# A change to a kernel

A Trainium2 kernel in Tile. Each change is traced through the code before it is run; then its result is given, and at the end why.

## The inputs

From the reference program:

~~~python
D_MODEL = 1024
BATCH = 1
SEQ = 256
DEPTH = 2
HEAD_DIM = 64
ROT_DIM = HEAD_DIM // 4
ROPE_THETA = 500000.0
QBLK = 128
DILATED_GROUPS = ((128, 1), (512, 4), (2048, 16))
A_HEADS_PER_GROUP = 2
A_HEADS = A_HEADS_PER_GROUP * len(DILATED_GROUPS)
B_HEADS = 4
IDX_HEADS = 4
IDX_DIM = 64
DSA_TOPK = 256
C_HEADS = 4
D_HEADS = 4
N_BRANCH = 4
D_FF = 2816
LN_EPS = 1e-5
DEEPNORM_ALPHA = (2 * DEPTH) ** 0.25
DEEPNORM_BETA = (8 * DEPTH) ** -0.25
A_QKV_W = 3 * A_HEADS * HEAD_DIM
B_QKV_W = 3 * B_HEADS * HEAD_DIM
IDX_Q_W = IDX_HEADS * IDX_DIM
IDX_K_W = IDX_DIM
IDX_W_W = IDX_HEADS
C_QKV_W = 3 * C_HEADS * HEAD_DIM
D_QKV_W = 3 * D_HEADS * HEAD_DIM
FG_W = D_HEADS
GATE_W = N_BRANCH * D_MODEL
OFF_B = A_QKV_W
OFF_IQ = OFF_B + B_QKV_W
OFF_IK = OFF_IQ + IDX_Q_W
OFF_IW = OFF_IK + IDX_K_W
OFF_C = OFF_IW + IDX_W_W
OFF_D = OFF_C + C_QKV_W
OFF_FG = OFF_D + D_QKV_W
OFF_GATE = OFF_FG + FG_W
N_IN = OFF_GATE + GATE_W
F32 = jnp.float32
~~~

The reference program's inputs, by name, type and shape:

~~~text
x: float32 [1, 256, 1024]
c: float32 [1, 1024]
ada_w: float32 [2, 1024, 9216]
ada_b: float32 [2, 9216]
ln_g: float32 [2, 3, 1024]
ln_b: float32 [2, 3, 1024]
ffn_w_in: float32 [2, 2, 1024, 5632]
ffn_w_out: float32 [2, 2, 2816, 1024]
mix_w_in: float32 [2, 1024, 7880]
mix_b_gate: float32 [2, 4096]
mix_b_forget: float32 [2, 4]
mix_w_branch: float32 [2, 896, 1024]
mix_w_out: float32 [2, 1024, 1024]
~~~

## The kernel

This version passes the check below. Parts that the changes do not touch are left out, as marked.

~~~python
import math
from contextlib import ExitStack
import numpy as np
import concourse.bass as bass
import concourse.tile as tile
from concourse import mybir
# ... lines 7 to 12 stand in the diff
D = 1024
T = 256
DEPTH = 2
DFF = 2816
NF = DFF // 128
KT = D // 128
HD = 64
ROT = 16
THETA = 500000.0
# ... lines 22 to 29 stand in the diff
CQ, CK, CV = C0, C0 + 256, C0 + 512
# ... lines 31 to 46 stand in the diff
    c[:, C_ID:C_ID + 128] = np.eye(128)
    c[:, C_ONE:C_ONE + 128] = 1.0
    c[:, C_Q:C_Q + 128] = 0.25
    c[:, C_SUF:C_SUF + 128] = (i[:, None] >= i[None, :])
    c[:, C_FOX:C_FOX + 128] = -(i[:, None] <= i[None, :]).astype(np.float32)
    c[:, C_FOX + 128:C_FOX + 256] = -1.0
    half = ROT // 2
    inv = np.float32(THETA) ** (-(np.arange(half, dtype=np.float32) * np.float32(2.0 / ROT)))
    ang = np.arange(T, dtype=np.float32)[:, None] * inv[None, :].astype(np.float32)
    cos, sin = np.cos(ang.astype(np.float64)).T, np.sin(ang.astype(np.float64)).T
    ct, st = np.ones((128, T)), np.zeros((128, T))
    for b in (0, 64):
        ct[b:b + 8], ct[b + 8:b + 16] = cos, cos
# ... lines 60 to 79 stand in the diff
    wp = ctx.enter_context(tc.tile_pool(name="wp", bufs=3))
    ap_ = ctx.enter_context(tc.tile_pool(name="ap", bufs=2))
    sp = ctx.enter_context(tc.tile_pool(name="sp", bufs=2))
    mp = ctx.enter_context(tc.tile_pool(name="mp", bufs=1))
    pacc = ctx.enter_context(tc.tile_pool(name="pacc", bufs=4, space=PSUM))
    pmm = ctx.enter_context(tc.tile_pool(name="pmm", bufs=2, space=PSUM))
    ptp = ctx.enter_context(tc.tile_pool(name="ptp", bufs=2, space=PSUM))
    def acc_bank():
        return pacc.tile([P, 512], F32, tag="acc", name="acc")
    def mm_bank():
# ... lines 90 to 134 stand in the diff
            return hi[:, off:off + w], lo[:, off:off + w]
        return get
    def split_mm(ps, w, xh, xl, start, stop, w_stationary=True):
        wh, wl = w
        if w_stationary:
            nc.tensor.matmul(ps, lhsT=wh, rhs=xh, start=start, stop=False)
            nc.tensor.matmul(ps, lhsT=wh, rhs=xl, start=False, stop=False)
            nc.tensor.matmul(ps, lhsT=wl, rhs=xh, start=False, stop=stop)
        else:
# ... lines 144 to 211 stand in the diff
    def next_mod(i, nxt):
        st = mods[nxt]
        gd = ap_.tile([P, KT], F32, tag="gd", bufs=2, name="gd")
        bd = ap_.tile([P, KT], F32, tag="bd", bufs=2, name="bd")
        nc.vector.tensor_mul(gd, gcol_sb[:, i], st["scale"])
        nc.vector.tensor_mul(bd, bcol_sb[:, i], st["scale"])
        nc.vector.tensor_add(bd, bd, st["shift"])
        return gd, bd
    def residual(t, rt, accs, G, g, b, u, gdbd, final):
        r = rt[:, t]
        st6 = sp.tile([P, 2, 6], F32, tag="st6", name="st6")
        for h in range(2):
            hs = slice(h * 512, (h + 1) * 512)
            nc.vector.tensor_tensor(r[:, hs], accs[h], G[:, hs], op=ALU.mult)
            nc.vector.scalar_tensor_tensor(r[:, hs], xt[t][:, hs], ALPHA, r[:, hs], op0=ALU.mult, op1=ALU.add)
            nc.vector.bn_stats(st6[:, h], r[:, hs])
        mv = sp.tile([P, 2], F32, tag="mvar", name="mvar")
        nc.vector.bn_aggr(mv, st6)
# ... lines 230 to 263 stand in the diff
        def hidden(f):
            w = load(w_in[fi, f].rearrange("p a b -> p (a b)"), 2048)
            ps = mm_bank()
            for g in range(2):
# ... lines 268 to 278 stand in the diff
            nc.vector.tensor_sub(hl, h, hh.bitcast(F32))
            hs_[f] = (hh, hl)
        def wo(j):
# ... lines 282 to 319 stand in the diff
        def proj(src, n):
            w = load(src.rearrange("p a b -> p (a b)"), KT * n * 128)
            ps = mm_bank()
            for j in range(n):
                for kt in range(KT):
                    split_mm(ps[:, j * 256:(j + 1) * 256], w(kt * n * 128 + j * 128, 128),
                             uh[:, kt, :], ul[:, kt, :], kt == 0, kt == KT - 1)
            return [ps[:, j * 256:(j + 1) * 256] for j in range(n)]
# ... lines 328 to 335 stand in the diff
            nc.gpsimd.tensor_tensor(q, q, t3, op=ALU.add)
            return q
        def plain(ps, scale, name):
            q = mp.tile([P, T], F32, tag="qk", bufs=QB, name=name)
            nc.scalar.activation(q, ps, AF.Copy, scale=scale)
            return q
        V = mp.tile([P, 2, 1152], F32, tag="V", bufs=1, name="V")
        wf = mp.tile([P, 2, 8], F32, tag="wf", bufs=1, name="wf")
        def vproj(srcs, width, cols, extra=0):
            pss = [mm_bank() for _ in range(2)]
            for hf in range(2):
                w = load(srcs[hf].rearrange("p a b -> p (a b)"), 4 * width)
                for t in range(2):
                    for k in range(4):
                        kt = hf * 4 + k
                        split_mm(pss[t][:, :width], w(k * width, width), uh[:, kt, t * 128:(t + 1) * 128],
                                 ul[:, kt, t * 128:(t + 1) * 128], kt == 0, kt == KT - 1, w_stationary=False)
            for t in range(2):
                if extra:
                    nc.scalar.copy(wf[:, t], pss[t][:, :extra])
                nc.scalar.copy(V[:, t, cols:cols + width - extra], pss[t][:, extra:width])
        def vh(br, h, t):
            o = {"B": 0, "C": 256, "D": 512, "A": 768}[br] + h * 64
            return V[:, t, o:o + 64]
        def hd(tiles, h):
            return tiles[h // 2][64 * (h % 2):64 * (h % 2) + 64]
        def scores(ps, q, k, cols=(0, 128)):
            nc.tensor.matmul(ps[:, cols[0]:cols[0] + 128], lhsT=q[:, 0:128], rhs=k[:, 0:128], start=True, stop=True)
            nc.tensor.matmul(ps[:, cols[1]:cols[1] + 256], lhsT=q[:, 128:256], rhs=k, start=True, stop=True)
        def transposed(p0, p1):
            ps = tp_bank()
            nc.tensor.transpose(ps[:, 0:128], p0, ident)
# ... lines 368 to 389 stand in the diff
                init = 3.0e38
                for j, (ps, mask, c) in enumerate(lst):
                    m = mn[:, 2 * t + j:2 * t + j + 1]
                    nc.vector.tensor_tensor_reduce(s_out[:, c], ps, mask, 1.0, init, ALU.add, ALU.min, accum_out=m)
                    init = m
                nc.scalar.activation(s_out[:, cols], s_out[:, cols], AF.Exp, bias=init, scale=-1.0, accum_out=su[:, t:t + 1])
            nc.vector.reciprocal(su, su)
            for t, (lst, cols) in enumerate(parts):
                nc.vector.tensor_scalar(s_out[:, cols], s_out[:, cols], su[:, t:t + 1], None, op0=ALU.mult)
# ... lines 399 to 407 stand in the diff
        isc = mp.tile([P, 384], F32, tag="isc", bufs=1, name="isc")
        for h in range(4):
            ps = acc_bank()
            scores(ps, hd(iq, h), ik[64 * (h % 2):64 * (h % 2) + 64])
            rel = sp.tile([P, 384], F32, tag="p", bufs=3, name="rel")
            nc.scalar.activation(rel, ps[:, :384], AF.Relu)
            for t, c in enumerate((slice(0, 128), slice(128, 384))):
                w = wf[:, t, h:h + 1]
                if h == 0:
# ... lines 417 to 456 stand in the diff
                ps1 = acc_bank()
                ps2 = acc_bank()
                dst = [(ps1, 0), (ps1, 256), (ps2, 0)]
                for g in range(3):
                    q, k = hd(qa, g * 2 + h), hd(ka, g * 2 + h)
# ... lines 462 to 483 stand in the diff
        merged = mp.tile([P, KT, T], F32, tag="big8", bufs=3, name="merged")
        mh = ml = None
        tg = {}
        def gates(bi, prs):
# ... lines 488 to 494 stand in the diff
                tg[bi, pr] = t
        KO = {0: (0, 1), 1: (1, 2), 2: (3, 2), 3: (5, 2)}
        def branch(bi, last):
            b = BR_ORDER[bi]
            k0, nk = KO[b]
            src = mbrA[l] if b == 0 else mbr[l, b - 1]
            w = load(src.rearrange("p a b -> p (a b)"), nk * D)
            for pr in range(4):
# ... lines 503 to 512 left out
                else:
                    nc.vector.scalar_tensor_tensor(t, t, 1.0, ps, op0=ALU.add, op1=ALU.mult)
                    eng = nc.vector if last else nc.gpsimd
                    eng.tensor_tensor(mg, mg, t, op=ALU.add)
                if last:
# ... lines 518 to 520 left out
                    nc.vector.scalar_tensor_tensor(lslice, mg, 0.5, hslice.bitcast(F32), op0=ALU.mult, op1=ALU.subtract)
        gates(0, range(4))
        step()
        branch(0, False)
        zm = mp.tile([P, 2048], F32, tag="big8", bufs=3, name="zm")[:, :1544]
        e = mp.tile([P, 2048], F32, tag="big8", bufs=3, name="e")[:, :1544]
        for h in range(4):
            ps = acc_bank()
# ... lines 529 to 535 stand in the diff
        nc.scalar.activation(e, zm, AF.Abs)
        nc.scalar.activation(e, e, AF.Exp, scale=-1.0)
        nc.scalar.activation(e, e, AF.Ln, bias=1.0)
        nc.vector.scalar_tensor_tensor(e, zm, 0.0, e, op0=ALU.max, op1=ALU.add)
        lf = sp.tile([P, 8], F32, tag="lf", bufs=1, name="lf")
# ... lines 541 to 547 stand in the diff
                nc.tensor.matmul(ps[:, 0:256], lhsT=suf, rhs=m0, start=True, stop=False)
                nc.tensor.matmul(ps[:, 128:256], lhsT=ones, rhs=m1, start=False, stop=True)
                nc.tensor.matmul(ps[:, 256:384], lhsT=suf, rhs=m1, start=True, stop=True)
# ... lines 551 to 564 stand in the diff
                    nc.gpsimd.tensor_scalar(lb[:, t], ones, lf[:, 4 * t + h:4 * t + h + 1], None, op0=ALU.mult)
                ps = acc_bank()
                q, k = hd(dq, h), hd(dk, h)
                nc.tensor.matmul(ps[:, 0:128], lhsT=q[:, 0:128], rhs=k[:, 0:128], start=True, stop=False)
                nc.tensor.matmul(ps[:, 0:128], lhsT=lb[:, 0], rhs=fox[:, 0:128], start=False, stop=True)
# ... lines 570 to 577 stand in the diff
        branch(2, False)
        gates(3, range(4))
        while steps:
            step()
        mh = mp.tile([P, KT, T], F32R, tag="big8", bufs=3, name="mh")
        ml = mp.tile([P, KT, T], F32R, tag="big8", bufs=3, name="ml")
        branch(3, True)
        accs = [acc_bank() for _ in range(4)]
        ws = []
        for c in range(4):
            w = load(mwo[l, c].rearrange("p a b -> p (a b)"), 2048)
            ws.append(w)
            if c < 2:
                for kk in range(2):
                    kt = 2 * c + kk
                    for t in range(2):
# ... lines 594 to 599 stand in the diff
        gdbd = next_mod(i, nxt)
        for t in range(2):
            for h in range(2):
                for c in (2, 3):
                    for kk in range(2):
                        kt = 2 * c + kk
                        split_mm(accs[t * 2 + h], ws[c](kk * D + h * 512, 512), mh[:, kt, t * 128:(t + 1) * 128],
# ... lines 607 to 636 stand in the diff
    r = {}
# ... lines 638 to 646 stand in the diff
    r["ln_g"] = A(ln_g.reshape(L * 3, D))
# ... lines 648 to 653 stand in the diff
    r["mik"] = A(np.concatenate([ik, ik], axis=-1))
    r["mpair"] = A(np.stack([np.concatenate([mi[..., a:a + 128], mi[..., b:b + 128]], axis=-1) for a, b in PAIRS], axis=1))
    v0 = np.concatenate([mi[..., IW0:IW0 + 4], mi[..., FG0:FG0 + 4], mi[..., BV:BV + 256], mi[..., CV:CV + 128]], axis=-1)
    r["mv0"] = A(v0.reshape(L, 128, 2, 4, 392).transpose(0, 2, 1, 3, 4))
    v1 = mi[..., AV:AV + 384]
    v2 = np.concatenate([mi[..., CV + 128:CV + 256], mi[..., DV:DV + 256]], axis=-1)
    r["mv12"] = A(np.stack([v1, v2], axis=1).reshape(L, 2, 128, 2, 4, 384).transpose(0, 1, 3, 2, 4, 5))
    r["mbrA"] = A(mix_w_branch[:, :128].reshape(L, 128, 1, D))
    r["mbr"] = A(mix_w_branch[:, 128:].reshape(L, 3, 2, 128, D).transpose(0, 1, 3, 2, 4))
# ... lines 663 to 669 stand in the diff
    from concourse.bass_utils import run_bass_kernel_spmd as _run
    ins = _layout(**{k: np.asarray(v) for k, v in inputs.items()})
# ... lines 672 to 681 left out
~~~

## The check

Each version is built for the chip and then run in the instruction-level simulator with its race detector on. The run must end, and the outputs must be finite and agree with the reference within bounds. A version can fail by a data race, a semaphore race, a deadlock, NaN or inf, wrong values, a read of memory that it has not written, or a refusal by the build. The simulator fills memory that was never written with NaN and refuses most reads of bytes that still belong to an earlier tile. Tile gives a tile its slot at its first write; tiles of one tag take their slots in the order in which the code first writes them, while other ready work may be reordered; a deadlock over slots is found when the kernel is built. The race detector takes semaphore waits and drains, with what follows from them, as order. Queue order serves between TensorE's matmuls and transposes, except in the row-tile case below; on another engine it does not order a compute instruction's write after an earlier compute instruction's read, whatever the distance. It also counts as data races, when nothing orders them, two engines on one PSUM bank and 32-partition quadrant, reads included; two matmuls from different row tiles of one tiling mode into one bank and quadrant; and two Pool instructions in which different Q7 cores both read or both write the same 16 partitions, the cores being counted from each operand's start partition. A wait on an engine's compute instruction covers its earlier compute instructions. Most reads of SBUF or PSUM bytes last written under another tensor's name are refused, padding included.

## Change 1, to the kernel above

~~~diff
--- before.py
+++ after.py
@@ -7,6 +7,7 @@
 from concourse._compat import with_exitstack
 F32 = mybir.dt.float32
 F32R = mybir.dt.float32r
+BF16 = mybir.dt.bfloat16
 AF = mybir.ActivationFunctionType
 ALU = mybir.AluOpType
 PSUM = bass.MemoryType.PSUM
@@ -22,8 +23,8 @@
 ALPHA = (2 * DEPTH) ** 0.25
 EPS = 1e-5
 TOPK = 64
-BIG = 1e30
-SENT = -3.0e38
+BIG = 2.0 ** 100
+SENT = -2.0 ** 127
 A0, B0, IQ0, IK0, IW0, C0, D0, FG0, G0 = 0, 1152, 1920, 2176, 2240, 2244, 3012, 3780, 3784
 AQ, AK, AV = A0, A0 + 384, A0 + 768
 BQ, BK, BV = B0, B0 + 256, B0 + 512
@@ -31,16 +32,20 @@
 DQ, DK, DV = D0, D0 + 256, D0 + 512
 PAIRS = [(IQ0, IQ0 + 128), (BQ, BQ + 128), (BK, BK + 128), (AQ, AQ + 128), (AQ + 256, AK),
          (AK + 128, AK + 256), (CQ, CQ + 128), (CK, CK + 128), (DQ, DQ + 128), (DK, DK + 128)]
-BR_ORDER = (1, 0, 2, 3)
+BR_ORDER = (0, 1, 2, 3)
 for _b in BR_ORDER:
     for _m in range(0, 8, 2):
         PAIRS.append((G0 + _b * D + _m * 128, G0 + _b * D + _m * 128 + 128))
 NQK = 10
 C_ID, C_ONE, C_Q, C_SUF, C_FOX = 0, 128, 256, 384, 512
 C_CQ, C_SQ, C_CK, C_SK = 768, 1024, 1280, 1536
-C_MC, C_MT, C_MA = 1792, 2176, 2560
-C_END = 2560 + 1152
-WB, QB = 4, 16
+C_END = 1792
+C_MC, C_MT, C_MA = 0, 384, 768
+M_END = 768 + 1152
+RB, WB, QB = 5, 6, 15
+HP = 300
+F0 = 4
+TG = 4
 def _consts():
     c = np.zeros((128, C_END), np.float32)
     i = np.arange(128)
@@ -60,20 +65,21 @@
         st[b:b + 8], st[b + 8:b + 16] = sin, -sin
     c[:, C_CQ:C_CQ + 256], c[:, C_SQ:C_SQ + 256] = -0.125 * ct, -0.125 * st
     c[:, C_CK:C_CK + 256], c[:, C_SK:C_SK + 256] = ct, st
+    m = np.zeros((128, M_END), np.float32)
     q0, q1, k = i[:, None], i[:, None] + 128, np.arange(256)[None, :]
     bad = lambda ok: np.where(ok, 0.0, BIG)
-    c[:, C_MC:C_MC + 128] = bad(k[:, :128] <= q0)
-    c[:, C_MC + 128:C_MC + 384] = bad(k <= q1)
-    c[:, C_MT:C_MT + 256] = -bad(i[:, None] < np.arange(256)[None, :])
-    c[:, C_MT + 256:C_MT + 384] = -bad(i[:, None] < i[None, :])
+    m[:, C_MC:C_MC + 128] = bad(k[:, :128] <= q0)
+    m[:, C_MC + 128:C_MC + 384] = bad(k <= q1)
+    m[:, C_MT:C_MT + 256] = -bad(i[:, None] < np.arange(256)[None, :])
+    m[:, C_MT + 256:C_MT + 384] = -bad(i[:, None] < i[None, :])
     rules = [lambda d: (d >= 0) & (d <= 128), lambda d: (d >= 0) & (d % 4 == 0), lambda d: (d >= 0) & (d % 16 == 0)]
     for g, rule in enumerate(rules):
-        c[:, C_MA + g * 128:C_MA + g * 128 + 128] = bad(rule(q0 - k[:, :128]))
-        c[:, C_MA + 384 + g * 256:C_MA + 384 + g * 256 + 256] = bad(rule(q1 - k))
-    return c
+        m[:, C_MA + g * 128:C_MA + g * 128 + 128] = bad(rule(q0 - k[:, :128]))
+        m[:, C_MA + 384 + g * 256:C_MA + 384 + g * 256 + 256] = bad(rule(q1 - k))
+    return c, m
 @with_exitstack
-def trunk(ctx: ExitStack, tc: tile.TileContext, x, xT, cT, ada0, ada, ada_b, gcol, bcol, ln_g, ln_b,
-          w_in, w_out, mik, mpair, mv0, mv12, mbrA, mbr, mwo, bgate, bforget, consts, out):
+def trunk(ctx: ExitStack, tc: tile.TileContext, x, xT, cT, crow, ada0, adac, adag, adab, w_in0, ada_b, gcol, bcol, ln_g, ln_b,
+          w_in, w_out, mik, mpair, mv0, mv12, mbrA, mbr, mwo, bgate, bforget, consts, masks, out):
     nc = tc.nc
     P = 128
     cp = ctx.enter_context(tc.tile_pool(name="cp", bufs=1))
@@ -90,45 +96,55 @@
         return pmm.tile([P, 512], F32, tag="mm", name="mm")
     def tp_bank():
         return ptp.tile([P, 512], F32, tag="tp", name="tp")
+    cond_row = cp.tile([P, D], F32, name="cond_row")
+    nc.scalar.dma_start(cond_row, crow.partition_broadcast(P))
+    adab_sb = cp.tile([P, DEPTH * 3, 2, KT], F32, name="adab")
+    nc.scalar.dma_start(adab_sb, adab)
+    cond = cp.tile([P, KT], F32, name="cond")
+    nc.scalar.dma_start(cond, cT)
+    def silu(v, n, tag):
+        t = sp.tile([P, n], F32, tag=tag, bufs=1, name="sg")
+        nc.scalar.activation(t, v, AF.Tanh, scale=0.5)
+        nc.vector.scalar_tensor_tensor(v, t, 1.0, v, op0=ALU.add, op1=ALU.mult)
+        nc.vector.tensor_scalar(v, v, 0.5, None, op0=ALU.mult)
+    silu(cond_row, D, "pa")
+    nc.gpsimd.tensor_scalar(adab_sb[:, :, 1], adab_sb[:, :, 1], 1.0, None, op0=ALU.add)
     cs = cp.tile([P, C_END], F32, name="cs")
-    cT_sb = cp.tile([P, KT], F32, name="cT")
-    xT_sb = mp.tile([P, KT, T], F32, tag="big8", bufs=3, name="xT")
-    nc.scalar.dma_start(cT_sb, cT)
-    nc.scalar.dma_start(cs, consts)
-    nc.scalar.dma_start(xT_sb, xT)
+    ms = cp.tile([P, M_END], BF16, name="ms")
     gcol_sb = cp.tile([P, 6, KT], F32, name="gcol")
     bcol_sb = cp.tile([P, 6, KT], F32, name="bcol")
-    nc.scalar.dma_start(gcol_sb, gcol)
-    nc.scalar.dma_start(bcol_sb, bcol)
-    bg_sb = cp.tile([P, DEPTH, 32], F32, name="bg")
+    hb_sb = cp.tile([P, DEPTH, 32], F32, name="hb")
     bf_sb = cp.tile([P, DEPTH, 4], F32, name="bf")
-    nc.scalar.dma_start(bg_sb, bgate)
-    nc.scalar.dma_start(bf_sb, bforget)
+    nhalf = cp.tile([P, 1], F32, name="nhalf")
+    nc.gpsimd.memset(nhalf, -0.5)
     xt = [ap_.tile([P, D], F32, tag=f"x{t}", bufs=1, name=f"x{t}") for t in range(2)]
-    for t in range(2):
-        nc.scalar.dma_start(xt[t], x[t])
     ident = cs[:, C_ID:C_ID + 128]
     ones = cs[:, C_ONE:C_ONE + 128]
-    ones1 = cs[:, C_ONE:C_ONE + 1]
-    nhalf = cp.tile([P, 1], F32, name="nhalf")
-    nc.gpsimd.memset(nhalf, -0.5)
-    hb_sb = cp.tile([P, DEPTH, 32], F32, name="hb")
-    nc.gpsimd.tensor_scalar(hb_sb, bg_sb, 0.5, None, op0=ALU.mult)
-    cond = cp.tile([P, KT], F32, name="cond")
-    nc.scalar.activation(cond, cT_sb, AF.Tanh, scale=0.5)
-    nc.vector.scalar_tensor_tensor(cond, cond, 1.0, cT_sb, op0=ALU.add, op1=ALU.mult)
-    nc.vector.tensor_scalar(cond, cond, 0.5, None, op0=ALU.mult)
+    def small_inputs():
+        silu(cond, KT, "sg8")
+        nc.sync.dma_start(cs, consts)
+        mf = mp.tile([P, 2048], F32, tag="big8", bufs=3, name="mf")
+        nc.sync.dma_start(mf[:, :M_END], masks)
+        nc.gpsimd.tensor_copy(ms, mf[:, :M_END])
+        nc.sync.dma_start(gcol_sb, gcol)
+        nc.sync.dma_start(bcol_sb, bcol)
+        nc.sync.dma_start(hb_sb, bgate)
+        nc.sync.dma_start(bf_sb, bforget)
+        nc.gpsimd.tensor_scalar(hb_sb, hb_sb, 0.5, None, op0=ALU.mult)
+        for t in range(2):
+            nc.sync.dma_start(xt[t], x[t])
     def load(src, n):
-        raw = wp.tile([P, 2048], F32, tag="raw", bufs=3, name="raw")
-        nc.sync.dma_start(raw[:, :n], src)
         half = n if n <= 1024 else n // 2
         parts = []
-        for o in range(0, n, half):
-            hi = wp.tile([P, 1024], F32R, tag="hi", bufs=WB, name="hi")
-            lo = wp.tile([P, 1024], F32R, tag="lo", bufs=WB, name="lo")
-            nc.scalar.copy(hi[:, :half], raw[:, o:o + half])
-            nc.vector.tensor_sub(lo[:, :half], raw[:, o:o + half], hi[:, :half].bitcast(F32))
-            parts.append((hi, lo))
+        with tc.high_priority(offset=HP):
+            for o in range(0, n, half):
+                raw = wp.tile([P, 1024], F32, tag="raw", bufs=RB, name="raw")
+                nc.sync.dma_start(raw[:, :half], src[:, o:o + half])
+                hi = wp.tile([P, 1024], F32R, tag="hi", bufs=WB, name="hi")
+                lo = wp.tile([P, 1024], F32R, tag="lo", bufs=WB, name="lo")
+                nc.scalar.copy(hi[:, :half], raw[:, :half])
+                nc.vector.tensor_sub(lo[:, :half], raw[:, :half], hi[:, :half].bitcast(F32))
+                parts.append((hi, lo))
         def get(off, w):
             hi, lo = parts[off // half]
             off %= half
@@ -144,68 +160,58 @@
             nc.tensor.matmul(ps, lhsT=xh, rhs=wh, start=start, stop=False)
             nc.tensor.matmul(ps, lhsT=xh, rhs=wl, start=False, stop=False)
             nc.tensor.matmul(ps, lhsT=xl, rhs=wh, start=False, stop=stop)
-    def ada_vec(l, s, v, done):
-        box = {}
-        def first():
-            acc = ap_.tile([P, D], F32, tag="adaacc", bufs=1, name="adaacc")
-            nc.gpsimd.memset(acc, 0.0)
-            if v:
-                nc.gpsimd.memset(acc[32:33, :], 1.0)
-            nc.gpsimd.dma_start(acc[0:1, :], ada_b[l, s, v])
-            box["acc"] = acc
-        def chunk(c):
-            acc = box["acc"]
-            raw = wp.tile([P, 2048], F32, tag="raw", bufs=3, name="raw")
-            nc.sync.dma_start(raw, ada[l, s, v, c].rearrange("p a b -> p (a b)"))
-            for j in range(2):
-                nc.vector.scalar_tensor_tensor(acc, raw[:, j * D:(j + 1) * D], cond[:, 2 * c + j:2 * c + j + 1], acc,
-                                               op0=ALU.mult, op1=ALU.add)
+    mods = {(l, s): {} for l in range(DEPTH) for s in range(3)}
+    def ada_cols(l, s, v):
+        key = ("shift", "scale")[v]
         def run(c):
             if c == 0:
-                first()
-            chunk(c)
+                mods[(l, s)][key] = ap_.tile([P, KT], F32, tag=key, bufs=2, name=key)
+            t = mods[(l, s)][key]
+            for n in (2 * c, 2 * c + 1):
+                raw = wp.tile([P, 1024], F32, tag="raw", bufs=RB, name="raw")
+                nc.sync.dma_start(raw, adac[l, s, v, n])
+                nc.vector.tensor_tensor_reduce(raw, raw, cond_row, 1.0, adab_sb[:, l * 3 + s, v, n:n + 1],
+                                               ALU.mult, ALU.add, accum_out=t[:, n:n + 1])
+        return [lambda c=c: run(c) for c in range(4)]
+    def ada_gate(l, s):
+        box = {}
+        def run(c):
+            if c == 0:
+                acc = ap_.tile([P, D], F32, tag="row", bufs=3, name="adaacc")
+                nc.gpsimd.memset(acc, 0.0)
+                nc.gpsimd.memset(acc[32:33, :], 1.0)
+                nc.gpsimd.dma_start(acc[0:1, :], ada_b[l, s, 2])
+                box["acc"] = acc
+            acc = box["acc"]
+            for k in (2 * c, 2 * c + 1):
+                raw = wp.tile([P, 1024], F32, tag="raw", bufs=RB, name="raw")
+                nc.sync.dma_start(raw, adag[l, s, k])
+                nc.vector.scalar_tensor_tensor(acc, raw, cond[:, k:k + 1], acc, op0=ALU.mult, op1=ALU.add)
             if c == 3:
-                done(box["acc"])
+                G = ap_.tile([P, D], F32, tag="row", bufs=3, name="G")
+                cm = ones if s == 1 else cs[:, C_Q:C_Q + 128]
+                for h in range(2):
+                    ps = tp_bank()
+                    nc.tensor.matmul(ps, lhsT=cm, rhs=acc[:, h * 512:(h + 1) * 512], start=True, stop=True)
+                    nc.scalar.copy(G[:, h * 512:(h + 1) * 512], ps)
+                mods[(l, s)]["G"] = G
         return [lambda c=c: run(c) for c in range(4)]
-    def to_cols(store, key):
-        def f(acc):
-            ps = tp_bank()
-            for n in range(KT):
-                nc.tensor.matmul(ps[:, n:n + 1], lhsT=acc[:, n * 128:(n + 1) * 128], rhs=ones1, start=True, stop=True)
-            t = ap_.tile([P, KT], F32, tag=key, bufs=2, name=key)
-            nc.vector.tensor_copy(t, ps[:, :KT])
-            store[key] = t
-        return f
-    def to_row(store, key, cmat):
-        def f(acc):
-            t = ap_.tile([P, D], F32, tag="G", bufs=1, name="G")
-            for h in range(2):
-                ps = tp_bank()
-                nc.tensor.matmul(ps, lhsT=cmat, rhs=acc[:, h * 512:(h + 1) * 512], start=True, stop=True)
-                nc.scalar.copy(t[:, h * 512:(h + 1) * 512], ps)
-            store[key] = t
-        return f
-    mods = {(l, s): {} for l in range(DEPTH) for s in range(3)}
-    def ada_steps(l, s, which):
-        st = mods[(l, s)]
-        cm = ones if s == 1 else cs[:, C_Q:C_Q + 128]
-        steps = []
-        for v in which:
-            steps += ada_vec(l, s, v, (to_cols(st, "shift"), to_cols(st, "scale"), to_row(st, "G", cm))[v])
-        return steps
     def new_u():
         uh = mp.tile([P, KT, T], F32R, tag="uh", bufs=1, name="uh")
         ul = mp.tile([P, KT, T], F32R, tag="ul", bufs=1, name="ul")
         return uh, ul
-    def modulate(src, uh, ul, gd, bd):
+    def modulate(src, uh, ul, gd, bd, on_act):
         n = src.shape[-1]
         nc.scalar.activation(uh, src, AF.Identity, bias=bd, scale=gd)
-        tmp = sp.tile([P, T], F32, tag="tmp", bufs=5, name="utmp")
-        nc.vector.tensor_scalar(tmp[:, :n], src, gd, bd, op0=ALU.mult, op1=ALU.add)
+        tmp = sp.tile([P, T], F32, tag="tmp", bufs=4, name="utmp")
+        if on_act:
+            nc.scalar.activation(tmp[:, :n], src, AF.Identity, bias=bd, scale=gd)
+        else:
+            nc.vector.tensor_scalar(tmp[:, :n], src, gd, bd, op0=ALU.mult, op1=ALU.add)
         nc.vector.tensor_sub(ul, tmp[:, :n], uh.bitcast(F32))
     def rows(i):
-        g = ap_.tile([P, D], F32, tag="grow", bufs=1, name="grow")
-        b = ap_.tile([P, D], F32, tag="brow", bufs=1, name="brow")
+        g = ap_.tile([P, D], F32, tag="row", bufs=3, name="grow")
+        b = ap_.tile([P, D], F32, tag="row", bufs=3, name="brow")
         nc.gpsimd.dma_start(g, ln_g[i].partition_broadcast(P))
         nc.gpsimd.dma_start(b, ln_b[i].partition_broadcast(P))
         return g, b
@@ -230,34 +236,37 @@
         rstd = sp.tile([P, 1], F32, tag="rstd", name="rstd")
         nc.gpsimd.tensor_scalar(rstd, mv[:, 1:2], EPS, None, op0=ALU.add)
         nc.gpsimd.tensor_tensor(rstd, rstd, nhalf, op=ALU.pow)
+        xn = ap_.tile([P, D], F32, tag=f"x{t}", bufs=1, name=f"x{t}")
+        if final:
+            for h in range(2):
+                hs = slice(h * 512, (h + 1) * 512)
+                nc.vector.scalar_tensor_tensor(xn[:, hs], r[:, hs], mv[:, 0:1], g[:, hs], op0=ALU.subtract, op1=ALU.mult)
+                nc.vector.scalar_tensor_tensor(xn[:, hs], xn[:, hs], rstd, b[:, hs], op0=ALU.mult, op1=ALU.add)
+                nc.sync.dma_start(out[t, :, hs], xn[:, hs])
+            return
         nc.vector.tensor_scalar(r, r, mv[:, 0:1], rstd, op0=ALU.subtract, op1=ALU.mult)
         if u is not None:
             gd, bd = gdbd
             for q in range(2):
-                ps = acc_bank()
+                ps = tp_bank()
                 for j in range(4):
                     kt = q * 4 + j
                     nc.tensor.transpose(ps[:, j * 128:(j + 1) * 128], r[:, kt * 128:(kt + 1) * 128], ident)
                 for j in range(4):
                     kt = q * 4 + j
                     modulate(ps[:, j * 128:(j + 1) * 128], u[0][:, kt, t * 128:(t + 1) * 128],
-                             u[1][:, kt, t * 128:(t + 1) * 128], gd[:, kt:kt + 1], bd[:, kt:kt + 1])
-        eng = nc.vector if final else nc.gpsimd
-        xn = ap_.tile([P, D], F32, tag=f"x{t}", bufs=1, name=f"x{t}")
+                             u[1][:, kt, t * 128:(t + 1) * 128], gd[:, kt:kt + 1], bd[:, kt:kt + 1], True)
         for h in range(2):
             hs = slice(h * 512, (h + 1) * 512)
-            eng.tensor_tensor(xn[:, hs], r[:, hs], g[:, hs], op=ALU.mult)
-            eng.tensor_tensor(xn[:, hs], xn[:, hs], b[:, hs], op=ALU.add)
-            if final:
-                nc.sync.dma_start(out[t, :, hs], xn[:, hs])
+            nc.gpsimd.tensor_tensor(xn[:, hs], r[:, hs], g[:, hs], op=ALU.mult)
+            nc.gpsimd.tensor_tensor(xn[:, hs], xn[:, hs], b[:, hs], op=ALU.add)
         xt[t] = xn
-    def ffn(l, s, u, nxt, steps):
+    def ffn(l, s, u, nxt, steps, first=False):
         fi = l * 2 + (1 if s == 2 else 0)
         i = l * 3 + s
         uh, ul = u
         steps = list(steps)
-        per = len(steps) / (NF - 3)
-        grow, brow = rows(i)
+        per = len(steps) / (NF - 3 - (F0 if first else 0))
         hs_, wo_ = {}, {}
         accs = None
         ran = 0
@@ -268,11 +277,13 @@
                 for kt in range(KT):
                     split_mm(ps[:, g * 256:(g + 1) * 256], w(kt * 256 + g * 128, 128),
                              uh[:, kt, :], ul[:, kt, :], kt == 0, kt == KT - 1)
+            post(f, ps[:, :256], ps[:, 256:])
+        def post(f, pg, pu):
             th = mp.tile([P, T], F32, tag="qk", bufs=QB, name="th")
-            nc.scalar.activation(th, ps[:, :256], AF.Tanh, scale=0.5)
-            nc.vector.scalar_tensor_tensor(th, th, 1.0, ps[:, :256], op0=ALU.add, op1=ALU.mult)
+            nc.scalar.activation(th, pg, AF.Tanh, scale=0.5)
+            nc.vector.scalar_tensor_tensor(th, th, 1.0, pg, op0=ALU.add, op1=ALU.mult)
             h = mp.tile([P, T], F32, tag="qk", bufs=QB, name="h")
-            nc.vector.tensor_tensor(h, th, ps[:, 256:], op=ALU.mult)
+            nc.vector.tensor_tensor(h, th, pu, op=ALU.mult)
             hh = mp.tile([P, T], F32R, tag="qk", bufs=QB, name="hh")
             hl = mp.tile([P, T], F32R, tag="qk", bufs=QB, name="hl")
             nc.scalar.copy(hh, h)
@@ -282,38 +293,50 @@
             if j not in wo_:
                 wo_[j] = load(w_out[fi, j].rearrange("p a b -> p (a b)"), 2048)
             return wo_[j]
-        def down(f, t):
-            w = wo(f // 2)
+        def down(f, t, h):
             hh, hl = hs_[f]
-            for h in range(2):
-                split_mm(accs[t * 2 + h], w((f % 2) * D + h * 512, 512), hh[:, t * 128:(t + 1) * 128],
-                         hl[:, t * 128:(t + 1) * 128], f == 0, f == NF - 1, w_stationary=False)
-        for f in range(NF):
+            split_mm(accs[t * 2 + h], wo(f // 2)((f % 2) * D + h * 512, 512), hh[:, t * 128:(t + 1) * 128],
+                     hl[:, t * 128:(t + 1) * 128], f == 0, f == NF - 1, w_stationary=False)
+        f0, j = 0, 0
+        if first:
+            f0 = F0
+            banks = [acc_bank() for _ in range(4)] + [mm_bank() for _ in range(2)] + [tp_bank() for _ in range(2)]
+            for n in range(KT):
+                first_block(n, u)
+                w = load(w_in0[n].rearrange("p a b -> p (a b)"), F0 * 256)
+                for k, ps in enumerate(banks):
+                    split_mm(ps[:, :256], w(k * 128, 128), uh[:, n], ul[:, n], n == 0, n == KT - 1)
+            small_inputs()
+            for f in range(F0):
+                post(f, banks[2 * f][:, :256], banks[2 * f + 1][:, :256])
+        for f in range(f0, NF):
             hidden(f)
-            while steps and ran < per * (f + 1):
+            while steps and ran < per * (f + 1 - f0):
                 steps.pop(0)()
                 ran += 1
-            if f >= 2 and f % 2 == 0 and f < NF - 2:
+            while 2 * j + 1 < min(f, NF - 4):
                 if accs is None:
                     accs = [acc_bank() for _ in range(4)]
-                for ff in (f - 2, f - 1):
+                for ff in (2 * j, 2 * j + 1):
                     for t in range(2):
-                        down(ff, t)
-        tail = range(NF - 4, NF)
+                        for h in range(2):
+                            down(ff, t, h)
+                j += 1
+        grow, brow = rows(i)
         G = mods[(l, s)]["G"]
         nu = new_u() if nxt is not None else None
         rt = mp.tile([P, 2, D], F32, tag="big8", bufs=3, name="rt")
         gdbd = next_mod(i, nxt) if nxt is not None else None
         for t in range(2):
-            for f in tail:
-                down(f, t)
+            for h in range(2):
+                for f in range(2 * j, NF):
+                    down(f, t, h)
             residual(t, rt, accs[t * 2:t * 2 + 2], G, grow, brow, nu, gdbd, nxt is None)
         return nu
     def mixer(l, u, nxt, steps):
         i = l * 3 + 1
         uh, ul = u
         steps = list(steps)
-        grow, brow = rows(i)
         def step():
             if steps:
                 steps.pop(0)()
@@ -328,8 +351,8 @@
         shuf = [(j ^ 8) if j < 16 else j for j in range(32)]
         def rope(ps, c, s, name):
             q = mp.tile([P, T], F32, tag="qk", bufs=QB, name=name)
-            t2 = sp.tile([P, T], F32, tag="tmp", bufs=5, name="t2")
-            t3 = sp.tile([P, T], F32, tag="tmp", bufs=5, name="t3")
+            t2 = sp.tile([P, T], F32, tag="tmp", bufs=4, name="t2")
+            t3 = sp.tile([P, T], F32, tag="tmp", bufs=4, name="t3")
             nc.vector.tensor_tensor(t2, ps, cs[:, s:s + 256], op=ALU.mult)
             nc.vector.tensor_tensor(q, ps, cs[:, c:c + 256], op=ALU.mult)
             nc.vector.stream_shuffle(t3, t2, shuf)
@@ -368,22 +391,25 @@
             nc.tensor.transpose(ps[:, 128:256], p1[:, 0:128], ident)
             nc.tensor.transpose(ps[:, 256:384], p1[:, 128:256], ident)
             pt = sp.tile([P, 384], F32, tag="pt", bufs=3, name="pt")
-            nc.vector.tensor_copy(pt, ps[:, :384])
+            nc.scalar.copy(pt, ps[:, :384])
             return pt
-        def pv(y, h, pairs):
-            o = y[64 * (h % 2):64 * (h % 2) + 64]
-            n = len(pairs)
-            for j, (v0, v1, pt) in enumerate(pairs):
-                nc.tensor.matmul(o[:, 0:256], lhsT=v0, rhs=pt[:, 0:256], start=j == 0, stop=False)
-                nc.tensor.matmul(o[:, 128:256], lhsT=v1, rhs=pt[:, 256:384], start=False, stop=j == n - 1)
+        def pv(y, heads):
+            n = len(heads[0])
+            for i in range(n):
+                for j in range(2):
+                    v0, v1, pt = heads[j][i]
+                    nc.tensor.matmul(y[64 * j:64 * j + 64, 0:256], lhsT=v0, rhs=pt[:, 0:256], start=i == 0, stop=False)
+                for j in range(2):
+                    v0, v1, pt = heads[j][i]
+                    nc.tensor.matmul(y[64 * j:64 * j + 64, 128:256], lhsT=v1, rhs=pt[:, 256:384], start=False, stop=i == n - 1)
         ys = {}
         def y_out(y, k):
-            yh = mp.tile([P, T], F32R, tag="yh", bufs=6, name="yh")
-            yl = mp.tile([P, T], F32R, tag="yl", bufs=6, name="yl")
+            yh = mp.tile([P, T], F32R, tag="yh", bufs=4, name="yh")
+            yl = mp.tile([P, T], F32R, tag="yl", bufs=4, name="yl")
             nc.scalar.copy(yh, y[:, :256])
             nc.vector.tensor_sub(yl, y[:, :256], yh.bitcast(F32))
             ys[k] = (yh, yl)
-        def soft(s_out, parts, sums_n):
+        def soft(s_out, parts):
             mn = sp.tile([P, 4], F32, tag="mn", bufs=3, name="mn")
             su = sp.tile([P, 2], F32, tag="su", bufs=3, name="su")
             for t, (lst, cols) in enumerate(parts):
@@ -399,9 +425,9 @@
         def soft_head(ps, mask):
             p = sp.tile([P, 384], F32, tag="p", bufs=3, name="p")
             s0, s1 = slice(0, 128), slice(128, 384)
-            soft(p, [([(ps[:, s0], mask[:, s0], s0)], s0), ([(ps[:, s1], mask[:, s1], s1)], s1)], 2)
+            soft(p, [([(ps[:, s0], mask[:, s0], s0)], s0), ([(ps[:, s1], mask[:, s1], s1)], s1)])
             return transposed(p[:, s0], p[:, s1])
-        mcaus = cs[:, C_MC:C_MC + 384]
+        mcaus = ms[:, C_MC:C_MC + 384]
         ik = rope(proj(mik[l], 1)[0], C_CK, C_SK, "ik")
         iq = [rope(p, C_CK, C_SK, f"iq{j}") for j, p in enumerate(proj(mpair[l, 0], 2))]
         vproj([mv0[l, 0], mv0[l, 1]], 392, 0, extra=8)
@@ -417,40 +443,32 @@
                     nc.vector.tensor_scalar(isc[:, c], rel[:, c], w, None, op0=ALU.mult)
                 else:
                     nc.vector.scalar_tensor_tensor(isc[:, c], rel[:, c], w, isc[:, c], op0=ALU.mult, op1=ALU.add)
-        wk = sp.tile([P, 384], F32, tag="p", bufs=3, name="wk")
+        wk = mp.tile([P, 384], F32, tag="wk", bufs=1, name="wk")
         nc.vector.scalar_tensor_tensor(isc, mcaus, SENT / BIG, isc, op0=ALU.mult, op1=ALU.add)
-        for t, c in enumerate((slice(0, 128), slice(128, 384))):
-            for rnd in range(TOPK // 8):
-                src = isc if rnd == 0 else wk
+        rounds = [(t, r) for r in range(TOPK // 8) for t in range(2)]
+        def topk(n):
+            for t, r in rounds[:n]:
+                c = (slice(0, 128), slice(128, 384))[t]
+                src = isc if r == 0 else wk
                 t8 = sp.tile([P, 8], F32, tag="t8", bufs=2, name="t8")
                 nc.vector.max(t8, src[:, c])
                 nc.vector.match_replace(wk[:, c], t8, src[:, c], SENT)
-        nc.vector.tensor_tensor(isc, isc, wk, op=ALU.is_equal)
-        nc.vector.tensor_scalar(isc, isc, BIG, None, op0=ALU.mult)
-        qb = [rope(p, C_CQ, C_SQ, f"q{j}") for j, p in enumerate(proj(mpair[l, 1], 2))]
-        kb = [rope(p, C_CK, C_SK, f"k{j}") for j, p in enumerate(proj(mpair[l, 2], 2))]
+            del rounds[:n]
         def attn_b():
+            topk(len(rounds))
+            nc.vector.tensor_tensor(isc, isc, wk, op=ALU.is_equal)
+            nc.vector.tensor_scalar(isc, isc, BIG, None, op0=ALU.mult)
             for j in range(2):
-                y = acc_bank()
+                pts = []
                 for h in (2 * j, 2 * j + 1):
                     ps = acc_bank()
                     scores(ps, hd(qb, h), hd(kb, h))
-                    pt = soft_head(ps, isc)
-                    pv(y, h, [(vh("B", h, 0), vh("B", h, 1), pt)])
+                    pts.append([(vh("B", h, 0), vh("B", h, 1), soft_head(ps, isc))])
+                y = acc_bank()
+                pv(y, pts)
                 y_out(y, 1 + j)
-        step()
-        a0, a1 = proj(mpair[l, 3], 2)
-        qa = [rope(a0, C_CQ, C_SQ, "qa0"), rope(a1, C_CQ, C_SQ, "qa1")]
-        a0, a1 = proj(mpair[l, 4], 2)
-        qa.append(rope(a0, C_CQ, C_SQ, "qa2"))
-        ka = [rope(a1, C_CK, C_SK, "ka0")]
-        a0, a1 = proj(mpair[l, 5], 2)
-        ka += [rope(a0, C_CK, C_SK, "ka1"), rope(a1, C_CK, C_SK, "ka2")]
-        step()
-        vproj([mv12[l, 0, 0], mv12[l, 0, 1]], 384, 768)
-        attn_b()
         def attn_a():
-            y = acc_bank()
+            heads = []
             for h in range(2):
                 p = sp.tile([P, 1152], F32, tag="pa", bufs=1, name="pa")
                 ps0 = acc_bank()
@@ -462,22 +480,45 @@
                     nc.tensor.matmul(ps0[:, g * 128:g * 128 + 128], lhsT=q[:, 0:128], rhs=k[:, 0:128], start=True, stop=True)
                     d, o = dst[g]
                     nc.tensor.matmul(d[:, o:o + 256], lhsT=q[:, 128:256], rhs=k, start=True, stop=True)
-                m = cs[:, C_MA:C_MA + 1152]
+                m = ms[:, C_MA:C_MA + 1152]
                 soft(p, [([(ps0[:, :384], m[:, 0:384], slice(0, 384))], slice(0, 384)),
                          ([(ps1, m[:, 384:896], slice(384, 896)), (ps2[:, :256], m[:, 896:1152], slice(896, 1152))],
-                          slice(384, 1152))], 2)
+                          slice(384, 1152))])
                 prs = []
                 for g in range(3):
                     pt = transposed(p[:, g * 128:g * 128 + 128], p[:, 384 + g * 256:640 + g * 256])
                     prs.append((vh("A", g * 2 + h, 0), vh("A", g * 2 + h, 1), pt))
-                pv(y, h, prs)
+                heads.append(prs)
+            y = acc_bank()
+            pv(y, heads)
             y_out(y, 0)
         step()
+        a0, a1 = proj(mpair[l, 3], 2)
+        qa = [rope(a0, C_CQ, C_SQ, "qa0"), rope(a1, C_CQ, C_SQ, "qa1")]
+        topk(2)
+        a0, a1 = proj(mpair[l, 4], 2)
+        qa.append(rope(a0, C_CQ, C_SQ, "qa2"))
+        ka = [rope(a1, C_CK, C_SK, "ka0")]
+        topk(2)
+        a0, a1 = proj(mpair[l, 5], 2)
+        ka += [rope(a0, C_CK, C_SK, "ka1"), rope(a1, C_CK, C_SK, "ka2")]
+        topk(2)
+        step()
+        vproj([mv12[l, 0, 0], mv12[l, 0, 1]], 384, 768)
+        topk(2)
+        qb = [rope(p, C_CQ, C_SQ, f"q{j}") for j, p in enumerate(proj(mpair[l, 1], 2))]
+        attn_a()
+        topk(2)
+        kb = [rope(p, C_CK, C_SK, f"k{j}") for j, p in enumerate(proj(mpair[l, 2], 2))]
+        topk(2)
+        step()
         cq = [plain(p, 0.125, f"cq{j}") for j, p in enumerate(proj(mpair[l, 6], 2))]
+        topk(2)
         ck = [plain(p, 1.0, f"ck{j}") for j, p in enumerate(proj(mpair[l, 7], 2))]
+        topk(2)
+        vproj([mv12[l, 1, 0], mv12[l, 1, 1]], 384, 384)
+        attn_b()
         step()
-        attn_a()
-        vproj([mv12[l, 1, 0], mv12[l, 1, 1]], 384, 384)
         dq = [plain(p, -0.125, f"dq{j}") for j, p in enumerate(proj(mpair[l, 8], 2))]
         dk = [plain(p, 1.0, f"dk{j}") for j, p in enumerate(proj(mpair[l, 9], 2))]
         step()
@@ -488,7 +529,7 @@
             b = BR_ORDER[bi]
             for pr in prs:
                 pp = proj(mpair[l, NQK + bi * 4 + pr], 2)
-                t = sp.tile([P, 2, T], F32, tag="tg", bufs=5, name="tg")
+                t = sp.tile([P, 2, T], F32, tag="tg", bufs=TG, name="tg")
                 for j in range(2):
                     k = b * 8 + pr * 2 + j
                     nc.scalar.activation(t[:, j], pp[j], AF.Tanh, bias=hb_sb[:, l, k:k + 1], scale=0.5)
@@ -529,7 +570,7 @@
             q, k = hd(cq, h), hd(ck, h)
             nc.tensor.matmul(ps[:, 0:256], lhsT=k[:, 0:128], rhs=q, start=True, stop=True)
             nc.tensor.matmul(ps[:, 256:384], lhsT=k[:, 128:256], rhs=q[:, 128:256], start=True, stop=True)
-            nc.vector.tensor_tensor(zm[:, h * 384:(h + 1) * 384], ps[:, :384], cs[:, C_MT:C_MT + 384], op=ALU.add)
+            nc.vector.tensor_tensor(zm[:, h * 384:(h + 1) * 384], ps[:, :384], ms[:, C_MT:C_MT + 384], op=ALU.add)
         for t in range(2):
             nc.vector.scalar_tensor_tensor(zm[:, 1536 + 4 * t:1540 + 4 * t], wf[:, t, 4:8], -1.0, bf_sb[:, l],
                                            op0=ALU.mult, op1=ALU.subtract)
@@ -541,7 +582,7 @@
         nc.gpsimd.tensor_copy(lf, e[:, 1536:1544])
         suf = cs[:, C_SUF:C_SUF + 128]
         for j in range(2):
-            y = acc_bank()
+            hv = []
             for h in (2 * j, 2 * j + 1):
                 m0, m1 = e[:, h * 384:h * 384 + 256], e[:, h * 384 + 256:h * 384 + 384]
                 ps = acc_bank()
@@ -551,14 +592,16 @@
                 a = zm[:, h * 384:(h + 1) * 384]
                 nc.vector.tensor_sub(a, a, ps[:, :384])
                 nc.scalar.activation(a, a, AF.Exp)
-                pv(y, h, [(vh("C", h, 0), vh("C", h, 1), a)])
+                hv.append([(vh("C", h, 0), vh("C", h, 1), a)])
+            y = acc_bank()
+            pv(y, hv)
             y_out(y, 3 + j)
         gates(1, range(4))
         step()
         branch(1, False)
         fox = cs[:, C_FOX:C_FOX + 256]
         for j in range(2):
-            y = acc_bank()
+            hv = []
             for h in (2 * j, 2 * j + 1):
                 lb = sp.tile([P, 2, P], F32, tag="lb", bufs=2, name="lb")
                 for t in range(2):
@@ -570,8 +613,9 @@
                 nc.tensor.matmul(ps[:, 128:384], lhsT=q[:, 128:256], rhs=k, start=True, stop=False)
                 nc.tensor.matmul(ps[:, 128:384], lhsT=lb[:, 0], rhs=fox, start=False, stop=False)
                 nc.tensor.matmul(ps[:, 256:384], lhsT=lb[:, 1], rhs=fox[:, 0:128], start=False, stop=True)
-                pt = soft_head(ps, mcaus)
-                pv(y, h, [(vh("D", h, 0), vh("D", h, 1), pt)])
+                hv.append([(vh("D", h, 0), vh("D", h, 1), soft_head(ps, mcaus))])
+            y = acc_bank()
+            pv(y, hv)
             y_out(y, 5 + j)
         gates(2, range(4))
         step()
@@ -594,6 +638,7 @@
                         for h in range(2):
                             split_mm(accs[t * 2 + h], w(kk * D + h * 512, 512), mh[:, kt, t * 128:(t + 1) * 128],
                                      ml[:, kt, t * 128:(t + 1) * 128], kt == 0, False, w_stationary=False)
+        grow, brow = rows(i)
         G = mods[(l, 1)]["G"]
         nu = new_u()
         rt = mp.tile([P, 2, D], F32, tag="big8", bufs=3, name="rt")
@@ -607,30 +652,22 @@
                                  ml[:, kt, t * 128:(t + 1) * 128], False, kt == KT - 1, w_stationary=False)
             residual(t, rt, accs[t * 2:t * 2 + 2], G, grow, brow, nu, gdbd, False)
         return nu
-    st = mods[(0, 0)]
+    xT_sb = mp.tile([P, KT, T], F32, tag="big8", bufs=3, name="xT")
+    c0 = sp.tile([P, KT, 2], F32, tag="c0", bufs=1, name="c0")
+    def first_block(n, u):
+        nc.sync.dma_start(xT_sb[:, n], xT[:, n])
+        for v in range(2):
+            raw = wp.tile([P, 1024], F32, tag="raw", bufs=RB, name="raw")
+            nc.sync.dma_start(raw, ada0[n, v])
+            nc.vector.tensor_tensor_reduce(raw, raw, cond_row, 1.0, adab_sb[:, 0, v, n:n + 1], ALU.mult, ALU.add,
+                                           accum_out=c0[:, n, v:v + 1])
+        modulate(xT_sb[:, n], u[0][:, n], u[1][:, n], c0[:, n, 1:2], c0[:, n, 0:1], False)
     u = new_u()
-    acc0 = mp.tile([P, KT, 2, P], F32, tag="big8", bufs=3, name="acc0")
-    nc.gpsimd.memset(acc0, 0.0)
-    nc.gpsimd.memset(acc0[32:33, :, 1], 1.0)
-    for v in range(2):
-        nc.gpsimd.dma_start(acc0[0:1, :, v], ada_b[0, 0, v].rearrange("o (a b) -> o a b", a=KT))
-    for n in range(KT):
-        raw = wp.tile([P, 2048], F32, tag="raw", bufs=3, name="raw")
-        nc.sync.dma_start(raw, ada0[n].rearrange("p a b -> p (a b)"))
-        a = acc0[:, n].rearrange("p a b -> p (a b)")
-        for k in range(KT):
-            nc.vector.scalar_tensor_tensor(a, raw[:, k * 256:(k + 1) * 256], cond[:, k:k + 1], a, op0=ALU.mult, op1=ALU.add)
-        ps = tp_bank()
-        for v in range(2):
-            nc.tensor.matmul(ps[:, v:v + 1], lhsT=acc0[:, n, v], rhs=ones1, start=True, stop=True)
-        cc = sp.tile([P, 2], F32, tag="cc", bufs=2, name="cc")
-        nc.vector.tensor_copy(cc, ps[:, :2])
-        modulate(xT_sb[:, n], u[0][:, n], u[1][:, n], cc[:, 1:2], cc[:, 0:1])
     for l in range(DEPTH):
-        u = ffn(l, 0, u, (l, 1), ada_steps(l, 0, (2,)) + ada_steps(l, 1, (0, 1, 2)))
-        u = mixer(l, u, (l, 2), ada_steps(l, 2, (0, 1)))
+        u = ffn(l, 0, u, (l, 1), ada_gate(l, 0) + ada_cols(l, 1, 0) + ada_cols(l, 1, 1), first=l == 0)
+        u = mixer(l, u, (l, 2), ada_gate(l, 1) + ada_cols(l, 2, 0) + ada_cols(l, 2, 1))
         nxt = (l + 1, 0) if l + 1 < DEPTH else None
-        u = ffn(l, 2, u, nxt, ada_steps(l, 2, (2,)) + (ada_steps(l + 1, 0, (0, 1)) if nxt else []))
+        u = ffn(l, 2, u, nxt, ada_gate(l, 2) + (ada_cols(l + 1, 0, 0) + ada_cols(l + 1, 0, 1) if nxt else []))
 def _layout(x, c, ada_w, ada_b, ln_g, ln_b, ffn_w_in, ffn_w_out, mix_w_in, mix_b_gate, mix_b_forget, mix_w_branch, mix_w_out):
     A = np.ascontiguousarray
     L = DEPTH
@@ -638,9 +675,12 @@
     r["x"] = A(x.reshape(2, 128, D))
     r["xT"] = A(x.reshape(T, KT, 128).transpose(2, 1, 0))
     r["cT"] = A(c.reshape(KT, 128).T)
-    aw = ada_w.reshape(L, KT, 128, 3, 3, D)
-    r["ada0"] = A(aw[0, :, :, 0, 0:2].reshape(KT, 128, 2, KT, 128).transpose(3, 1, 0, 2, 4).reshape(KT, 128, KT, 256))
-    r["ada"] = A(aw.reshape(L, 4, 2, 128, 3, 3, D).transpose(0, 4, 5, 1, 3, 2, 6))
+    r["crow"] = A(c.reshape(D))
+    aw = ada_w.reshape(L, D, 3, 3, KT, 128)
+    r["adac"] = A(aw[:, :, :, 0:2].transpose(0, 2, 3, 4, 5, 1))
+    r["ada0"] = A(r["adac"][0, 0].transpose(1, 0, 2, 3))
+    r["adag"] = A(aw[:, :, :, 2].transpose(0, 2, 1, 3, 4).reshape(L, 3, KT, 128, D))
+    r["adab"] = A(ada_b.reshape(L * 3, 3, KT, 128)[:, 0:2].transpose(3, 0, 1, 2))
     r["ada_b"] = A(ada_b.reshape(L, 3, 3, 1, D))
     r["gcol"] = A(ln_g.reshape(L * 3, KT, 128).transpose(2, 0, 1))
     r["bcol"] = A(ln_b.reshape(L * 3, KT, 128).transpose(2, 0, 1))
@@ -648,6 +688,7 @@
     r["ln_b"] = A(ln_b.reshape(L * 3, D))
     wi = ffn_w_in.reshape(2 * L, KT, 128, 2, NF, 128)
     r["w_in"] = A(wi.transpose(0, 4, 2, 1, 3, 5).reshape(2 * L, NF, 128, KT, 256))
+    r["w_in0"] = A(r["w_in"][0, :F0].transpose(2, 1, 0, 3))
     r["w_out"] = A(ffn_w_out.reshape(2 * L, NF // 2, 2, 128, D).transpose(0, 1, 3, 2, 4))
     mi = mix_w_in.reshape(L, KT, 128, -1).transpose(0, 2, 1, 3)
     ik = mi[..., IK0:IK0 + 64]
@@ -663,7 +704,7 @@
     r["mwo"] = A(mix_w_out.reshape(L, 4, 2, 128, D).transpose(0, 1, 3, 2, 4))
     r["bgate"] = A(mix_b_gate.reshape(L, 32, 128).transpose(2, 0, 1))
     r["bforget"] = A(np.broadcast_to(mix_b_forget[None], (128, L, 4)))
-    r["consts"] = _consts()
+    r["consts"], r["masks"] = _consts()
     return r
 def kernel(**inputs):
     import concourse.bacc as _bacc
~~~

### Trace

1. Hunks in order.
- Constants: `BF16`; `BIG = 2**100`, `SENT = -2**127`; `BR_ORDER = (0,1,2,3)`; masks move to `m`; `RB, WB, QB = 5, 6, 15`, `TG = 4`.
- Prologue: `cond_row`, `adab_sb`, bf16 `ms`, `small_inputs`; `load` uses 1024-wide `raw` under `high_priority`.
- `ada_cols`, `ada_gate`; `adaacc`, `G`, `grow`, `brow` share tag `row`, 3 slots; `tmp` 5 to 4.
- `residual`: final path; transposes into `tp_bank`.
- `ffn`: first block on 8 banks, new `down` loop, `rows` moved late.
- `mixer`: `pv` interleaves two heads; `yh`/`yl` 6 to 4; `topk` spread; `attn_a` precedes `attn_b`.
- Main loop and `_layout`: new step lists and arrays.

2. Constants. `SENT / BIG = -2**27`, and `2**100 * -2**27 = -2**127`, finite in fp32. Index scores added to it vanish in rounding, so masked entries equal `SENT`, `is_equal` gives 1, and they stay masked. 0 and ±2**100 are exact in bf16. `gpsimd.tensor_copy(ms, mf[:, :M_END])` is SBUF to SBUF from partition 0 and reads only the 1920 columns the DMA wrote.

3. Layouts. `adac[l,s,v,n]` is [output column p, input d], multiplied by the broadcast `cond_row` and summed from `adab_sb[:, l*3+s, v, n]`; index 1 got `+1.0`, matching the old `memset(acc[32:33], 1.0)` for scale. `adag[l,s,k]` is rows k*128+p, paired with `cond[:, k]`. `w_in0[n]` is [128, f, 256], so `w(k*128, 128)` is f = k//2, gate or up = k%2, matching `post(f, banks[2f], banks[2f+1])`. `modulate` gets `c0[:,n,1]` as scale and `c0[:,n,0]` as shift. `PAIRS` and `gates` both follow `BR_ORDER`.

4. First reads. Does the first block read anything `small_inputs` loads? It reads `cond_row`, `adab_sb`, `xT_sb`, `c0` and `raw`, all written earlier. `cs`, `cond` after silu, `gcol_sb` and `xt` are first read in the steps, `next_mod` and `residual`, which come later.

5. First block banks. 4+2+2 tiles fill the three pools; each holds one group, `start` at n = 0, `stop` at n = 7. `first_block` no longer uses PSUM, and `post` frees all eight without needing a bank. `hidden(4)` then gets its `mm` slot.

6. `down` loop. Steps number 12. Normal: `per = 12/19`, done by f = 18; first: `12/15`, done by f = 18 or 19, before `G` is read. At f = 2, j = 0 runs; at f = 4 in the first call j = 0, 1 run; the bound 18 stops at j = 9, leaving tail 18..21. Tag `qk`: first call holds 8 `hh`/`hl` plus 4 for `hidden(4)`, 12 of 15. `hi` in the tail: `wo(9)` and `wo(10)` stay live, 4 of 6.

7. Tag `row`, three slots. Sequence per sublayer: `adaacc`, `G`, `grow`, `brow`. `brow` needs the `adaacc` slot, whose last readers are the two matmuls producing `G`, earlier in program order. The next `adaacc` needs a slot freed by `residual`. In the mixer this is the first `step()`, after the index scores; the `residual` readers of `G`, `grow`, `brow` depend on nothing in the mixer. `shift`/`scale` hold one live tile of two. No cycle arises here.

8. `residual`. `xn` is now declared earlier but written after the reads of old `xt[t]`, which frees the single slot. `modulate(..., True)` reads the `tp` bank twice on ScalarE only; VectorE reads `tmp` and `uh` in SBUF. In the final path `(r - mean) * g`, then `* rstd + b`, equals the normalised form; out receives both halves.

9. `pv` flags. Heads write partitions 0-63 and 64-127 of one bank. The Trainium skill, "PSUM — Partial Sum Buffer", says `first_mm` clears bits over the bank only in the quadrants written, so the second head's start leaves the first head's bits set. Each start covers columns 0:256, and 128:256 then accumulates. All operands contract over 128 partitions, so there are no different row tiles.

10. Tag `pt`, three slots. `attn_a` now does `heads.append(prs)` and calls `pv(y, heads)` after both heads, so six `pt` tiles exist: a0, a1, a2, b0, b1, b2 in write order. Is a fourth slot ever free for b0? a0..a2 take the three slots. Each is released after its readers in `pv`. Program order in `pv` for i = 0: M1 = (j0, a0, 0:256), M2 = (j1, b0, 0:256), M3 = (j0, a0, 128:256), M4 = (j1, b0, 128:256). b0 needs a0's slot, hence M1 and M3 complete. M2 needs b0.

11. Does M3 have to follow M2? By data it overlaps only M1, at partitions 0-63; M2 is on 64-127. If the scheduler may lift M3 over M2, head 0's six matmuls run first and free the slots. But all four write the same tile `y` in one bank, and Tile tracks same-bank access within a tensor, giving two TensorE instructions queue order. An order edge M2 before M3 closes the cycle: M3 after M2, M2 after the write of b0, b0 after release of a0, release after M3. The printed lines give no fourth slot; whether that edge is drawn across quadrants is builder behaviour, and the Trainium skill does not say. In the old code `pv(y, h, prs)` ran per head, three tiles for three slots; that bound has gone.

12. `acc` in `attn_a`. Four slots: head 0 takes three, head 1's `ps0` the fourth, `ps1`, `ps2` and `y` reuse banks freed by `soft`. If head 0's matmuls must run early, `y` takes its slot at M1, while tag order places its first write after head 1's three banks. Those need only head 0's `soft`, so this is satisfiable. Head 1's `p` needs the single `pa` slot, freed by head 0's transposes, which finish since a0..a2 have slots. The escape in step 11 is therefore otherwise open; only the order inside `pv` decides.

13. Other tags. `qk`: `ik`, `iq` are dead after the scores; `qa`, `ka`, `qb`, `kb`, `cq`, `ck` total 14, and `dq`, `dk` follow release of `qa`, `ka`. `yh`: ys0, ys1, ys2 live; `branch(0)` frees ys0; ys3, ys4 make 4; `branch(1)` frees two before ys5, ys6. `tg`: 4 per branch, consumed by `branch`. `attn_b` and branch D hold two `pt` each. `topk`: eight calls of 2 exhaust 16 rounds; `wk` is written at r = 0 before reading. `V` columns for B (0:256) and A (768:1152) are written before use. `big8`: `xT`, `mf`, `rt` fit three.

14. Space. `raw` falls 24 to 20 KiB, `hi`/`lo` rise 16, masks save 3.75, `row` saves 4, `cond_row` adds 4, smaller rings save about 8. Growth is small; the total cannot be formed.

15. Weighing. No value, race or unwritten-read fault turned up. The one fault is six live `pt` tiles against three slots in `attn_a`: in written order M2 stands before the matmul that frees its slot. The forecast is a slot deadlock found at build. A pass would need the scheduler to run head 0's matmuls into `y` ahead of M2.

Verdict before the run: it deadlocks (chance of passing: 30 in 100).

### Result

The version deadlocked.

~~~text
DeadlockException: Deadlock detected!
Tile tp_3078 (needed by I-3079, InstMatmult from kernel.py::390) is waiting for a slot of tag 'tp' (without tag= or offset=, a tile's tag is its name) of pool 'ptp' (bufs=2); all of that tag's slots are held by tp_3066, tp_3072.
Tile pt_3070 (needed by I-3071, InstTensorCopy from kernel.py::394) is waiting for a slot of tag 'pt' (without tag= or offset=, a tile's tag is its name) of pool 'sp' (bufs=3); all of that tag's slots are held by pt_3032, pt_3038, pt_3044.
Tile tg_4088 (needed by I-4089, InstActivation from kernel.py::535) is waiting for a slot of tag 'tg' (without tag= or offset=, a tile's tag is its name) of pool 'sp' (bufs=4); all of that tag's slots are held by tg_3720, tg_3784, tg_3848, tg_3912.
Tile mm_4167 (needed by I-4168, InstMatmult from kernel.py::156) is waiting for a slot of tag 'mm' (without tag= or offset=, a tile's tag is its name) of pool 'pmm' (bufs=2); all of that tag's slots are held by mm_4039, mm_4103.
Tile hi_4297 (needed by I-4299, InstTensorCopy from kernel.py::145) is waiting for a slot of tag 'hi' (without tag= or offset=, a tile's tag is its name) of pool 'wp' (bufs=6); all of that tag's slots are held by hi_3923, hi_4157, hi_4163, hi_4221, hi_4227, hi_4291.
Tile raw_4607 (needed by I-4608, InstDMACopy from kernel.py::142) is waiting for a slot of tag 'raw' (without tag= or offset=, a tile's tag is its name) of pool 'wp' (bufs=5); all of that tag's slots are held by raw_4295, raw_4479, raw_4485, raw_4543, raw_4549.
If the tiles on a line above must be live at the same time, raise bufs= for their tag or give some of them another tag.
  line 719, in kernel: with tile.TileContext(nc) as tc:
~~~

## Trying a fix

Steps 10 and 11 found it: pt_3032, pt_3038 and pt_3044 are head 0's three tiles, pt_3070 is head 1's first, and tp_3066, tp_3072 and tp_3078 are head 1's three transposes. Pairing each group's heads needs only two live pt tiles.

~~~diff
--- before.py
+++ after.py
@@ -394,13 +394,13 @@
             nc.scalar.copy(pt, ps[:, :384])
             return pt
-        def pv(y, heads):
+        def pv(y, heads, first=True, last=True):
             n = len(heads[0])
             for i in range(n):
                 for j in range(2):
                     v0, v1, pt = heads[j][i]
-                    nc.tensor.matmul(y[64 * j:64 * j + 64, 0:256], lhsT=v0, rhs=pt[:, 0:256], start=i == 0, stop=False)
+                    nc.tensor.matmul(y[64 * j:64 * j + 64, 0:256], lhsT=v0, rhs=pt[:, 0:256], start=first and i == 0, stop=False)
                 for j in range(2):
                     v0, v1, pt = heads[j][i]
-                    nc.tensor.matmul(y[64 * j:64 * j + 64, 128:256], lhsT=v1, rhs=pt[:, 256:384], start=False, stop=i == n - 1)
+                    nc.tensor.matmul(y[64 * j:64 * j + 64, 128:256], lhsT=v1, rhs=pt[:, 256:384], start=False, stop=last and i == n - 1)
         ys = {}
         def y_out(y, k):
@@ -469,7 +469,7 @@
                 y_out(y, 1 + j)
         def attn_a():
-            heads = []
+            probs = []
             for h in range(2):
-                p = sp.tile([P, 1152], F32, tag="pa", bufs=1, name="pa")
+                p = mp.tile([P, 2048], F32, tag="big8", bufs=3, name="pa")[:, :1152]
                 ps0 = acc_bank()
                 ps1 = acc_bank()
@@ -485,11 +485,12 @@
                          ([(ps1, m[:, 384:896], slice(384, 896)), (ps2[:, :256], m[:, 896:1152], slice(896, 1152))],
                           slice(384, 1152))])
+                probs.append(p)
+            y = acc_bank()
+            for g in range(3):
                 prs = []
-                for g in range(3):
+                for h, p in enumerate(probs):
                     pt = transposed(p[:, g * 128:g * 128 + 128], p[:, 384 + g * 256:640 + g * 256])
-                    prs.append((vh("A", g * 2 + h, 0), vh("A", g * 2 + h, 1), pt))
-                heads.append(prs)
-            y = acc_bank()
-            pv(y, heads)
+                    prs.append([(vh("A", g * 2 + h, 0), vh("A", g * 2 + h, 1), pt)])
+                pv(y, prs, g == 0, g == 2)
             y_out(y, 0)
         step()
~~~

Each group's two pt tiles are consumed before the next group's second tile needs a reused slot. Both probability tiles fit big8: the previous rt, then two pa tiles, all released without needing merged, zm or e. PSUM flags still open and close each head once. No slot is added, and pa shrinks to 1024 columns. The remaining risks are the SBUF total, counted near 207 of 208 KiB, and a hidden fault elsewhere in the large change. Chance of passing: 77 in 100.

The patched version passed the check.

The run confirms that two live `pt` tiles per group remove the deadlock; it was not run on a chip. The patch cures the fault for the check and keeps the head interleaving. It gives up `attn_a`'s use of the single `pa` slot: both heads now draw on `big8`, so those softmaxes wait on that ring. The space total given with the patch, near 207 KiB, cannot count any tile that the left-out lines may hold. No other printed `pv` call shows the slip.

## Why change 1 failed

The deciding rule, shown by the check's text and the message, is that a slot returns only after its tile's last reader, and a reader that must run ahead of that one must not need the same slot. Before the change `pv(y, h, prs)` ran per head, three tiles for three slots. That the shared tile `y` holds the written order is likely; the message names no edge.

On a chip. The build stops while the instructions are being ordered, so no program exists and nothing reaches a chip.

The trace in hindsight. The forecast was right. Step 10 decided it. Step 11 closed the cycle on a guess about the builder's ordering of matmuls into `y`. The result settles the outcome, though not the edge: no slot was freed, so head 0's matmuls did not run ahead, although step 12 left that open.

Step 6 has one false count. "Steps number 12" fails for the last `ffn`, which has 4.

Step 13's `yh` release rested on left-out lines of `branch`. The patched version passed, so no second fault that the check finds was left.

To carry over. When a consumer call moves out of a per-head loop and interleaves the heads, count the tiles of each tag created before it against `bufs`. Where they exceed it, check whether a reader of a tile without a slot must run before the last readers of the tiles that hold the slots. The written order into a shared tile can be what forces this.
